# A change to a kernel

A Trainium2 kernel in Tile. Each change is traced through the code before it is run; then its result is given, and at the end why.

## The inputs

From the reference program:

~~~python
D_MODEL = 1024
BATCH = 1
SEQ = 1024
DEPTH = 1
M_HEADS = 4
M_QK = 128
M_V = 256
M_CHUNK = 128
A_HEADS = 8
A_DH = 64
A_DV = 2 * A_DH
Q_BLOCK = 128
ROPE_THETA = 10000.0
D_FF = 2816
CONV_W = 3
EPS = 1e-6
M_QK_W = M_HEADS * M_QK
M_V_W = M_HEADS * M_V
N_GATE = 4 * M_HEADS
A_QK_W = A_HEADS * 2 * A_DH
A_V_W = A_HEADS * A_DV
SPLITS = (M_QK_W, M_QK_W, M_V_W, M_V_W, N_GATE, A_QK_W, A_QK_W, A_V_W, D_MODEL, D_MODEL)
D_IN = sum(SPLITS)
kernel_name = "hybrid_mlstm_diffattn_convffn_encoder"
_first_inputs = setup_inputs
_narrow_inputs = setup_inputs
~~~

The reference program's inputs, by name, type and shape:

~~~text
x: float32 [1, 1024, 1024]
norm1: float32 [1, 1024]
w_in: float32 [1, 1024, 8208]
gate_bias: float32 [1, 16]
m_out_norm: float32 [1, 1024]
q_norm: float32 [1, 64]
k_norm: float32 [1, 64]
lam_q1: float32 [1, 64]
lam_k1: float32 [1, 64]
lam_q2: float32 [1, 64]
lam_k2: float32 [1, 64]
a_out_norm: float32 [1, 128]
p_a: float32 [1, 1024, 1024]
p_b: float32 [1, 1024, 1024]
w_o: float32 [1, 1024, 1024]
norm2: float32 [1, 1024]
w_up: float32 [1, 1024, 5632]
conv_w: float32 [1, 3, 1, 5632]
conv_b: float32 [1, 5632]
w_down: float32 [1, 2816, 1024]
~~~

## The kernel

This version passes the check below. Parts that the changes do not touch are left out, as marked.

~~~python
from contextlib import ExitStack
import numpy as np
import concourse.bass as bass
import concourse.tile as tile
from concourse import mybir
from concourse.masks import make_identity
from concourse._compat import with_exitstack
F32 = mybir.dt.float32
F32R = mybir.dt.float32r
AF = mybir.ActivationFunctionType
ALU = mybir.AluOpType
AX = mybir.AxisListType
PSUM = bass.MemoryType.PSUM
DRAM = bass.MemoryType.DRAM
P = 128
S = 1024
D = 1024
KT = D // P
NB = S // P
MH, MQK, MV = 4, 128, 256
AH, DH, DV = 8, 64, 128
DFF = 2816
NFF = DFF // P
EPS = 1e-6
LAM_INIT = 0.2
O_MQ, O_MK, O_MV, O_MO, O_MG = 0, 512, 1024, 2048, 3072
O_AQ, O_AK, O_AV, O_GA, O_GB = 3088, 4112, 5136, 6160, 7184
NEG = -1.0e30
MG = 4
NW = 4
NR = 1
HAG = ()
HAN = 4
PA = (0, 0, 0, 0, 0, 0, 1, 1)
PAW = 2
NH = 4
PRO = 4
LAST = (2, 2, 2, 2, 0, 0, 0, 0)
TURN0 = {1: (0,), 2: (2, 3)}
TURN1 = {1: (1,)}
def bc(ap, shape):
    return ap.broadcast_to(shape)
class Kern:
    def __init__(self, nc, tc, ctx, I):
        self.nc, self.tc, self.I = nc, tc, I
        self.wp = ctx.enter_context(tc.tile_pool(name="wp", bufs=1))
        self.cp = ctx.enter_context(tc.tile_pool(name="cp", bufs=1))
        self.dr = ctx.enter_context(tc.tile_pool(name="dr", bufs=1, space=DRAM))
        self.n = 0
        self.gst, self.ng, self.ny = {}, 0, 0
    def nm(self, s):
        self.n += 1
        return f"{s}_{self.n}"
    def psum(self, ctx, small, nbig=2):
        self.nbig = nbig
        self.pp = ctx.enter_context(self.tc.tile_pool(name=self.nm("pp"), bufs=1, space=PSUM, reuse_waits="tile"))
        self.sm = small
    def big(self, dt=F32):
        return self.pp.tile([P, 1024], dt, tag="big", bufs=self.nbig, name=self.nm("big"))
    def small(self, dt=F32, tag="sm"):
        return self.pp.tile([P, 512], dt, tag=tag, bufs=self.sm[tag], name=self.nm(tag))
    def split(self, hi, lo, src, lo_eng=None):
        self.nc.scalar.copy(hi, src)
        (lo_eng or self.nc.vector).tensor_tensor(lo, src, hi.bitcast(F32), op=ALU.subtract)
    def wgran(self, loads, lo_eng=None):
        nc = self.nc
        raw = self.wp.tile([P, 1024], F32, tag="wraw", bufs=NR, name=self.nm("wraw"))
        for view, src in loads:
            nc.sync.dma_start(view(raw), src)
        hi = self.wp.tile([P, 1024], F32R, tag="whi", bufs=NH, name=self.nm("whi"))
        lo = self.wp.tile([P, 1024], F32R, tag="wlo", bufs=NW, name=self.nm("wlo"))
        self.split(hi, lo, raw, lo_eng)
        return hi, lo
    def load_w(self, srcs, lo_eng=None):
        w = Weights(self, srcs, lo_eng)
        for g in range(2):
            w.load(g)
            w.make(g)
        return w
    def mm3(self, ps, a, b, start, stop, again=False):
        mm = self.nc.tensor.matmul
        mm(ps, a[0], b[0], start=start, stop=False, skip_group_check=again)
        mm(ps, a[0], b[1], start=False, stop=False, skip_group_check=again)
        mm(ps, a[1], b[0], start=False, stop=stop, skip_group_check=again)
    def proj_cm(self, ps, w, c0, x, half):
        for _ in self.proj_cm_g(ps, w, c0, x, half):
            pass
    def proj_cm_g(self, ps, w, c0, x, half):
        t = slice(half * 512, half * 512 + 512)
        for k in range(KT):
            wh, wl = w(k)
            self.mm3(ps, (wh[:, c0:c0 + P], wl[:, c0:c0 + P]),
                     (x[0][k][:, t], x[1][k][:, t]), k == 0, k == KT - 1)
            if k % 2 == 1:
                yield
    def proj_tm(self, ps, w, x, blk):
        for _ in self.proj_tm_g(ps, w, x, blk):
            pass
    def proj_tm_g(self, ps, w, x, blk):
        t = slice(blk * P, blk * P + P)
        for k in range(KT):
            self.mm3(ps, (x[0][k][:, t], x[1][k][:, t]), w(k), k == 0, k == KT - 1)
            if k % 4 == 3:
                yield
    def gate_w(self, gg):
        if gg not in self.gst and gg < 8:
            self.gst[gg] = self.load_w(self.gate_src(gg))
    def gate_src(self, gg):
        off = (O_GA, O_GB)[gg // 4] + (gg % 4) * 256
        return [self.I["w_in"][0][:, off:off + 256]]
    def gates(self, count, pool, ahead=False):
        for _ in range(count):
# ... lines 113 to 122 left out
            tg = pool.tile([P, 512], F32, tag="raw", bufs=2, name=self.nm("tg"))
            self.nc.scalar.activation(tg, ps, AF.Tanh, scale=0.5)
            self.nc.sync.dma_start(self.sig_d[gidx][m * P:(m + 1) * P, half * 512:half * 512 + 512], tg)
    def load_ha(self, rtile):
        self.ha = ([], [])
        for k in range(KT):
            self.ha[0].append(self.xs("hah", F32R))
            self.ha[1].append(self.xs("hal", F32R))
            raw = rtile(k)
            self.nc.sync.dma_start(raw, self.ha_d[k * P:(k + 1) * P, :])
            self.split(self.ha[0][k], self.ha[1][k], raw, self.nc.gpsimd if k in HAG else None)
    def early_ya(self, tg, wide):
        m = self.ny
        self.ny += 1
# ... lines 137 to 139 left out
        ps = self.big() if wide else None
        for half in range(2):
# ... lines 142 to 146 left out
class Weights:
    def __init__(self, K, srcs, lo_eng=None):
        self.K, self.srcs, self.lo_eng = K, srcs, lo_eng
        self.raw, self.gr = None, []
    def load(self, g):
        K = self.K
        self.raw = K.wp.tile([P, 1024], F32, tag="wraw", bufs=NR, name=K.nm("wraw"))
        off = 0
        for s in self.srcs:
            n = s.shape[-1]
            K.nc.sync.dma_start(self.raw.rearrange("p (k c) -> p k c", k=4)[:, :, off:off + n],
                                s[g * 512:(g + 1) * 512].rearrange("(k p) c -> p k c", p=P))
            off += n
    def make(self, g, after=None):
        K = self.K
        hi = K.wp.tile([P, 1024], F32R, tag="whi", bufs=NH, name=K.nm("whi"))
        lo = K.wp.tile([P, 1024], F32R, tag="wlo", bufs=NW, name=K.nm("wlo"))
        if after is None:
            K.split(hi, lo, self.raw, self.lo_eng)
        else:
            with K.tc.issue_after(after):
                K.split(hi, lo, self.raw, self.lo_eng)
        self.gr.append((hi.rearrange("p (k c) -> p k c", k=4), lo.rearrange("p (k c) -> p k c", k=4)))
    def __call__(self, k):
        h, l = self.gr[k // 4]
        return h[:, k % 4], l[:, k % 4]
def rstd_pow(K, out, ss, n, scr, width):
    K.nc.vector.tensor_scalar(scr, ss, 1.0 / n, EPS, op0=ALU.mult, op1=ALU.add)
    K.nc.gpsimd.tensor_tensor(out, scr, K.mhalf[:scr.shape[0], :width], op=ALU.pow)
def norm_transpose(K, xb, xT, gain, tmp, half, dst, psf):
    nc = K.nc
    xs = []
    for b4 in range(4):
        x = xb(half * 4 + b4)
        ss = tmp.tile([P, 2], F32, tag="nss", bufs=8, name=K.nm("nss"))
        junk, o = dst(x)
        nc.scalar.activation(junk, x, AF.Square, accum_out=ss[:, 0:1])
        r = tmp.tile([P, 1], F32, tag="nr", bufs=8, name=K.nm("nr"))
# ... lines 185 to 189 left out
        ps = psf(k)
        for b4 in range(4):
# ... lines 192 to 195 left out
def mlstm(K, xn, g1, gate_bias, ha_d):
    nc, tc, I = K.nc, K.tc, K.I
    w_in = I["w_in"][0]
    V, G, A, T = nc.vector, nc.gpsimd, nc.scalar, nc.tensor
    R = 36
    with tc.tile_pool(name="ml", bufs=1, reuse_waits="tile") as mp, ExitStack() as es:
        K.psum(es, {"pj": 2, "cr": 4}, 1)
        def row(tag="rA", bufs=None):
            return mp.tile([R, 1024], F32, tag="r4", bufs=9, name=K.nm("row"))
        def c8(name):
            return mp.tile([R, 8], F32, tag=name, name=name)
        mom = K.cp.tile([P, 8], F32, tag="mom", name="mom")
        nc.sync.dma_start(mom, I["m_out_norm"][0].rearrange("(k p) -> p k", p=P))
        V.tensor_scalar(mom, mom, 0.5, None, op0=ALU.mult)
        xv = I["x"][0]
        def load_x(half):
            r = []
            for b4 in range(4):
                blk = half * 4 + b4
                t = mp.tile([P, 1024], F32, tag="r4", bufs=9, name=K.nm("x"))
                nc.sync.dma_start(t, xv[blk * P:(blk + 1) * P, :])
                r.append(t)
            return r
        def norm(xs, half):
            norm_transpose(K, lambda blk: xs[blk % 4], xn, g1, mp, half,
                           lambda x: (K.big(), x), lambda k: K.small(tag="cr"))
        def project(h, first=False):
# ... lines 223 to 227 left out
            qT = mp.tile([P, 1024], F32, tag="qT", bufs=2, name=K.nm("qT"))
            kT = mp.tile([P, 1024], F32, tag="kT", bufs=1, name=K.nm("kT"))
            va = mp.tile([P, 8, MV + 1], F32, tag="va", bufs=2, name=K.nm("va"))
# ... lines 231 to 248 left out
            kt = mp.tile([P, 8, P], F32, tag="kt", bufs=2, name=K.nm("kt"))
# ... lines 250 to 257 left out
        graw = mp.tile([P, 8, 16], F32, tag="graw", name="graw")
        nc.sync.dma_start(graw, w_in[:, O_MG:O_MG + 16].rearrange("(k p) c -> p k c", p=P))
        gwh = K.wp.tile([P, 8, P], F32R, tag="whi", bufs=NH, name="gwh")
        gwl = K.wp.tile([P, 8, P], F32R, tag="wlo", bufs=NW, name="gwl")
        G.memset(gwh.bitcast(F32), 0.0)
        G.memset(gwl.bitcast(F32), 0.0)
        rb = mp.tile([R, 2], F32, tag="rb", name="rb")
# ... lines 265 to 273 left out
        for half in range(2):
# ... lines 275 to 279 left out
        def ch(r):
            return r.rearrange("p (c l) -> p c l", l=P)
        FW, BW = slice(0, 4), slice(32, 36)
# ... lines 283 to 285 left out
        for rows, pos in ((FW, 0), (BW, P - 1)):
# ... lines 287 to 290 left out
        A.activation(e, e, AF.Exp, scale=-1.0)
        A.activation(e, e, AF.Ln, bias=1.0)
        V.scalar_tensor_tensor(gf, gf, 0.0, e, op0=ALU.min, op1=ALU.subtract)
# ... lines 294 to 297 left out
        for t_ in (g, me, mn, mpv):
            G.memset(t_, 0.0)
        def scan(dst, a_, b_, rows, n, rev, op0, op1, init):
            s = slice(n - 1, None, -1) if rev else slice(0, n)
            V.tensor_tensor_scan(dst[rows, s], a_[rows, s], b_[rows, s], init, op0=op0, op1=op1)
        for rows, rev in ((FW, False), (BW, True)):
            scan(b, rst, gf, rows, 1024, rev, ALU.mult, ALU.add, 0.0)
        V.tensor_tensor(gi, gi, b, op=ALU.subtract)
        c = gi
        for rows, rev in ((FW, False), (BW, True)):
            scan(M, rneg, c, rows, 1024, rev, ALU.add, ALU.max, NEG)
        for rows, pos in ((FW, P - 1), (BW, 0)):
            V.tensor_copy(g[rows].rearrange("p (c o) -> p c o", o=1), ch(b)[rows, :, pos:pos + 1])
            V.tensor_copy(me[rows].rearrange("p (c o) -> p c o", o=1), ch(M)[rows, :, pos:pos + 1])
        V.tensor_tensor(ml, g, me, op=ALU.add)
        for rows, rev in ((FW, False), (BW, True)):
# ... lines 314 to 317 left out
        V.tensor_tensor(gm, g, mn, op=ALU.subtract)
        V.tensor_tensor(a1, gm, mpv, op=ALU.add)
        A.activation(a1, a1, AF.Exp)
        def b8(t_):
            return bc(t_.rearrange("p (c o) -> p c o", o=1), [R, 8, P])
        nu = M
        V.tensor_tensor(ch(nu), ch(M), b8(mpv), op=ALU.max)
        u_d = K.dr.tile([R, 1024], F32, tag="u_d", name="u_d")
        iw_d = K.dr.tile([R, 1024], F32, tag="iw_d", name="iw_d")
        a1_d = K.dr.tile([R, 8], F32, tag="a1_d", name="a1_d")
# ... lines 328 to 331 left out
        V.tensor_tensor(ch(iw), b8(mpv), ch(nu), op=ALU.subtract)
        A.activation(iw, iw, AF.Exp)
        G.dma_start(iw_d, iw)
        V.tensor_tensor(e2, b, nu, op=ALU.add)
        A.activation(e2, e2, AF.Exp, scale=-1.0)
        V.tensor_tensor(ch(e1), ch(c), b8(gm), op=ALU.add)
        A.activation(e1, e1, AF.Exp)
        cols = []
        for nme, r_ in (("cT", c), ("e1T", e1), ("e2T", e2)):
# ... lines 341 to 343 left out
            t_ = mp.tile([P, 8, R], F32, tag=nme, name=nme)
# ... lines 345 to 347 left out
        a1b = mp.tile([P, 2, 32], F32, tag="a1b", name="a1b")
# ... lines 349 to 351 left out
        def ogate(h):
            wo = K.load_w([w_in[:, O_MO + h * MV:O_MO + (h + 1) * MV]])
            t1 = mp.tile([P, 2, 1024], F32, tag="t1", bufs=1, name=K.nm("t1"))
            for cb in range(2):
                for half in range(2):
                    ps = K.small(tag="pj")
                    K.proj_cm(ps, wo, cb * P, xn, half)
                    A.activation(t1[:, cb, half * 512:half * 512 + 512], ps, AF.Tanh, scale=0.5)
            return t1
        def core(h, qT, kT, kt, va):
# ... lines 362 to 366 left out
            for d in range(2):
                rr = 32 * d + h
                pm = mp.tile([P, 1024], F32, tag="r4", bufs=9, name=K.nm("pm"))
# ... lines 370 to 377 left out
                qs = mp.tile([P, 1024], F32, tag="r4", bufs=9, name=K.nm("qs"))
                G.dma_start(qs, bc(iw_d[rr:rr + 1, :], [P, 1024]))
                G.tensor_tensor(qs, qT, qs, op=ALU.mult)
                kw = mp.tile([P, 8, P], F32, tag="r4", bufs=9, name=K.nm("kw"))
                V.tensor_tensor(kw, kt, bc(e1T[:, :, rr:rr + 1], [P, 8, P]), op=ALU.mult)
                dirs.append([pm, qs, kw, None])
            hs = mp.tile([P, 8, MV], F32, tag="hs", bufs=1, name=K.nm("hs"))
            junk = mp.tile([P, MV], F32, tag="mjunk", bufs=1, name=K.nm("mjunk"))
            for i in range(8):
                for d in range(2):
# ... lines 388 to 395 left out
                    if i < 7:
                        kv = K.small(tag="cr")
                        T.matmul(kv[:, :MV + 1], kw[:, j, :], va[:, j, :], start=True, stop=True)
                        Cn = mp.tile([P, MV + 1], F32, tag="C", bufs=4, name=K.nm("C"))
# ... lines 400 to 405 left out
                    dn = mp.tile([P, 2], F32, tag="dn", bufs=4, name=K.nm("dn"))
# ... lines 407 to 414 left out
                if i >= 4:
                    ss = mp.tile([P, 6], F32, tag="mss", bufs=4, name=K.nm("mss"))
# ... lines 417 to 422 left out
        def finish(h, hs, t1):
            for cb in range(2):
                for half in range(2):
                    t = slice(half * 512, half * 512 + 512)
                    ps = K.small(tag="cr")
                    for j in range(4):
                        T.transpose(ps[:, j * P:(j + 1) * P], hs[:, half * 4 + j, cb * P:(cb + 1) * P], K.ident)
                    V.tensor_scalar(t1[:, cb, t], t1[:, cb, t], 1.0, mom[:, 2 * h + cb:2 * h + cb + 1],
                                    op0=ALU.add, op1=ALU.mult)
                    V.tensor_tensor(t1[:, cb, t], t1[:, cb, t], ps, op=ALU.mult)
                nc.sync.dma_start(ha_d[(2 * h + cb) * P:(2 * h + cb + 1) * P, :], t1[:, cb, :])
# ... lines 434 to 442 left out
def attention(K, xn, hb_d):
    nc, tc, I = K.nc, K.tc, K.I
    w_in = I["w_in"][0]
    V, G, A, T = nc.vector, nc.gpsimd, nc.scalar, nc.tensor
    with tc.tile_pool(name="at", bufs=1, reuse_waits="tile") as ap, ExitStack() as es:
        K.psum(es, {"pj": 1, "po": 1, "pt": 2})
        aon = ap.tile([P, 1], F32, tag="aon", name="aon")
        nc.sync.dma_start(aon, I["a_out_norm"][0].rearrange("(p o) -> p o", o=1))
        V.tensor_scalar(aon, aon, 1.0 - LAM_INIT, None, op0=ALU.mult)
        lq = ap.tile([P, 4, DH], F32, tag="gq", name="lq")
        for j, nme in enumerate(("lam_q1", "lam_k1", "lam_q2", "lam_k2")):
            nc.sync.dma_start(lq[:, j, :], bc(I[nme], [P, DH]))
        lam = ap.tile([P, 4], F32, tag="lam", name="lam")
# ... lines 456 to 461 left out
        cos = ap.tile([P, 8, 32], F32, tag="cos", name="cos")
        sin = ap.tile([P, 8, 32], F32, tag="sin", name="sin")
        nc.sync.dma_start(cos, I["rope_cos"].rearrange("(b p) f -> p b f", p=P))
        nc.sync.dma_start(sin, I["rope_sin"].rearrange("(b p) f -> p b f", p=P))
        gq = ap.tile([P, 2, 2, DH], F32, tag="gq", name="gq")
# ... lines 467 to 473 left out
        QD, TD = 3, 2
        def later(n, f):
            pend.append([n, f])
        def tick():
            for p in list(pend):
                p[0] -= 1
                if p[0] <= 0:
                    pend.remove(p)
                    p[1]()
        def flush():
            while pend:
                tick()
        def src_v(hp):
            return [w_in[:, O_AV + hp * 256:O_AV + hp * 256 + 256]]
        def src_qk(h):
            return [w_in[:, O_AQ + h * 128:O_AQ + h * 128 + 128], w_in[:, O_AK + h * 128:O_AK + h * 128 + 128]]
        def load_v(hp, w=None):
            o = Obj()
            o.w = w or K.load_w(src_v(hp), G)
            o.v = [(ap.tile([P, 8, DV], F32R, tag="vh", bufs=3, name=K.nm("vh")),
                    ap.tile([P, 8, DV], F32R, tag="vl", bufs=3, name=K.nm("vl"))) for _ in range(2)]
            return o
        def v_piece(o, bp, tag="pj"):
            ps = K.small(tag=tag)
            for j in range(2):
                yield from K.proj_tm_g(ps[:, j * 256:(j + 1) * 256], o.w, xn, bp * 2 + j)
            raw = ap.tile([P, 512], F32, tag="raw", bufs=2, name=K.nm("raw"))
            A.copy(raw, ps)
            p3 = raw.rearrange("p (j v) -> p j v", j=2)
            for hh in range(2):
                t = slice(bp * 2, bp * 2 + 2)
                K.split(o.v[hh][0][:, t, :], o.v[hh][1][:, t, :], p3[:, :, hh * DV:(hh + 1) * DV])
        def load_qk(h, w=None):
            o = Obj()
            o.w = w or K.load_w(src_qk(h), G)
            o.q, o.k, o.st = [], [], {}
            return o
        def qk_piece(o, bp, tag="pj"):
# ... lines 512 to 514 left out
            raw = ap.tile([P, 512], F32, tag="raw", bufs=2, name=K.nm("raw"))
            A.copy(raw, ps)
            sq = ap.tile([P, 512], F32, tag="sq", bufs=1, name=K.nm("sq"))
# ... lines 518 to 521 left out
            ss = ap.tile([P, 24], F32, tag="qss", bufs=2, name=K.nm("qss"))
# ... lines 523 to 527 left out
            later(QD, lambda: qk_rope(o, bp, raw, sq, ss))
        def v4(t_):
            return t_.rearrange("p (b g f) -> p b g f", b=2, g=8)
        def v5(t_):
            return t_.rearrange("p (b g h f) -> p b g h f", b=2, g=4, h=2)
        def qk_rope(o, bp, m1, m2, ss):
# ... lines 534 to 540 left out
            st = ap.tile([P, 2, 8, DH], F32R, tag="st", bufs=2, name=K.nm("st"))
# ... lines 542 to 547 left out
        def qk_turn(o, bp):
# ... lines 549 to 551 left out
            q_ = ap.tile([P, 2, 256], F32R, tag="qst", bufs=5, name=K.nm("qst"))
            if bp % 2 == 0:
                o.k.append(ap.tile([P, 2, 2, 512], F32R, tag="kst", bufs=3, name=K.nm("kst")))
# ... lines 555 to 571 left out
        def soft(o, st, j):
            t = slice(j * P, (j + 1) * P)
            if j == 0:
                st.inv = ap.tile([P, 8], F32, tag="inv", bufs=3, name=K.nm("inv"))
            sm = ap.tile([P, 8], F32, tag="smx", bufs=3, name=K.nm("smx"))
# ... lines 577 to 583 left out
            for c_ in range(2):
                sp = sps[c_]
                V.tensor_reduce(sm[:, c_:c_ + 1], sp, op=ALU.max, axis=AX.X, negate=True)
                p_ = ap.tile([P, 1024], F32, tag=f"p{c_}", bufs=3 - 2 * c_, name=K.nm("p"))
# ... lines 588 to 594 left out
        def step(h, qp):
            st = Obj()
            st.h, st.qp, st.w = h, qp, []
            st.inv = None
            return st
        def av(st, hook):
# ... lines 601 to 604 left out
            def turn(kp):
                pt = K.small(tag="pt")
                for kk in range(2):
                    for j in range(2):
                        kb = kp * 2 + kk
                        T.transpose(pt[:, kk * 256 + j * P:kk * 256 + (j + 1) * P], st.w[j][:, kb * P:(kb + 1) * P], K.ident)
                wh = ap.tile([P, 512], F32R, tag="wTh", bufs=3, name=K.nm("wTh"))
                wl = ap.tile([P, 512], F32R, tag="wTl", bufs=3, name=K.nm("wTl"))
                K.split(wh, wl, pt)
                wT.append((wh, wl))
# ... lines 615 to 627 left out
            st.og = ap.tile([P, 256], F32, tag="og", bufs=2, name=K.nm("og"))
            A.copy(st.og, po)
            st.po = po
        def tail1(st):
            po, inv = st.po, st.inv
            for j in range(2):
                T.transpose(po[:, j * P:(j + 1) * P], st.og[:, j * P:(j + 1) * P], K.ident)
            for j in range(2):
                A.activation(st.og[:, j * P:(j + 1) * P], po[:, j * P:(j + 1) * P], AF.Square, accum_out=inv[:, 2 + j:3 + j])
            for j in range(2):
                V.scalar_tensor_tensor(inv[:, 4 + j:5 + j], inv[:, 2 + j:3 + j], inv[:, j:j + 1], inv[:, j:j + 1], op0=ALU.mult, op1=ALU.mult)
            rstd_pow(K, inv[:, 2:4], inv[:, 4:6], DV, inv[:, 6:8], 2)
        def tail2(st):
            po, inv = st.po, st.inv
            for j in range(2):
                t = slice(j * P, (j + 1) * P)
                V.tensor_scalar(st.og[:, t], po[:, t], inv[:, 2 + j:3 + j], inv[:, j:j + 1], op0=ALU.mult, op1=ALU.mult)
            for j in range(2):
                t = slice(j * P, (j + 1) * P)
                T.transpose(po[:, t], st.og[:, t], K.ident)
            oT = ap.tile([P, 256], F32, tag="oT", bufs=1, name=K.nm("oT"))
            A.activation(oT, po, AF.Copy, scale=aon)
            nc.sync.dma_start(hb_d[st.h * DV:(st.h + 1) * DV, st.qp * 256:st.qp * 256 + 256], oT)
        def run(g):
            for _ in g:
                tick()
        def both(g1, g2):
            live = [g1, g2]
            while live:
                for g in list(live):
                    if next(g, live) is live:
                        live.remove(g)
                    elif g is g2:
                        tick()
        on = vn = None
        wts = [None, None]
        def is_v(h):
            return h % 2 == 1 and h + 1 < AH
        def vtile():
            tag = ("vh", "vl")[K.ny % 2]
            t = ap.tile([P, 8, DV], F32R, tag=tag, bufs=3, name=K.nm("ya"))
            return t.bitcast(F32).rearrange("p k c -> p (k c)")
        def rtile(k):
            t = ap.tile([P, 8, DV], F32, tag=("vh", "vl")[k % 2], bufs=3, name=K.nm("hraw"))
            return t.rearrange("p k c -> p (k c)")
# ... lines 673 to 728 left out
        on = load_qk(1)
# ... lines 730 to 752 left out
        for _ in range(PAW):
            run(K.early_ya(vtile(), True))
        tail2(steps[-1])
def merge_ffn(K, ha_d, hb_d, out):
    nc, tc, I = K.nc, K.tc, K.I
    V, G, A, T = nc.vector, nc.gpsimd, nc.scalar, nc.tensor
    with tc.tile_pool(name="mf", bufs=1, reuse_waits="tile") as fp, ExitStack() as es:
        K.psum(es, {"sm": 4})
        bufs = {"wk": 2, "B": 16, "acc": 8}
        def g4(name, dt=F32, tag="A"):
            if tag == "A":
                return K.xs(name, dt)
            return fp.tile([P, 1024], dt, tag=tag, bufs=bufs[tag], name=K.nm(name))
        def h2(name, tag):
            return [g4(name + "h", F32R, tag) for _ in range(KT)], [g4(name + "l", F32R, tag) for _ in range(KT)]
        ya = [g4("ya", tag="acc") for _ in range(KT)]
# ... lines 769 to 771 left out
        def load_hb():
            k = len(hb[0])
            raw = g4("hraw", tag="wk")
            G.dma_start(raw, hb_d[k * P:(k + 1) * P, :])
            hb[0].append(g4("hbh", F32R, "B"))
            hb[1].append(g4("hbl", F32R, "B"))
            K.split(hb[0][k], hb[1][k], raw)
        y = None
        for gidx, (hx, pname) in enumerate(((K.ha, "p_a"), (hb, "p_b"))):
            if gidx == 1:
                while len(hb[0]) < KT:
                    load_hb()
                y = h2("y", "A")
            for cg in range(4):
                if gidx == 0 and K.ny >= 2 * cg + 2:
                    continue
                w = K.load_w([I[pname][0][:, cg * 256:cg * 256 + 256]])
                for cb in range(2):
# ... lines 790 to 794 left out
                    for half in range(2):
# ... lines 796 to 798 left out
                        if gidx == 0:
                            if len(hb[0]) < KT:
                                load_hb()
                            V.scalar_tensor_tensor(ya[m][:, t], tg[:, t], 1.0, ps, op0=ALU.add, op1=ALU.mult)
                        else:
                            V.scalar_tensor_tensor(tg[:, t], tg[:, t], 1.0, ps, op0=ALU.add, op1=ALU.mult)
                            V.tensor_tensor(tg[:, t], tg[:, t], ya[m][:, t], op=ALU.add)
                            K.split(y[0][m][:, t], y[1][m][:, t], tg[:, t])
        xv = I["x"][0]
        acc = []
        for blk in range(NB):
            a_ = g4("x1", tag="acc")
            nc.sync.dma_start(a_, xv[blk * P:(blk + 1) * P, :])
            acc.append(a_)
        g2 = fp.tile([P, KT], F32, tag="g2", name="g2")
        nc.sync.dma_start(g2, I["norm2"][0].rearrange("(k p) -> p k", p=P))
        pw = []
        def pair(k):
            if k % 2 == 0:
                pw.append(K.big())
            return pw[-1][:, k % 2 * 512:k % 2 * 512 + 512]
        def wo_piece(w, cg, b0):
            ps = K.small()
            for j in range(2):
                K.proj_tm(ps[:, j * 256:(j + 1) * 256], w, y, b0 + j)
            for j in range(2):
                a_ = acc[b0 + j][:, cg * 256:cg * 256 + 256]
                V.scalar_tensor_tensor(a_, ps[:, j * 256:(j + 1) * 256], 0.5, a_, op0=ALU.mult, op1=ALU.add)
        def wo(cg):
            return K.load_w([I["w_o"][0][:, cg * 256:cg * 256 + 256]])
# ... lines 829 to 833 left out
        up = Up(K, g4, acc, g2, fp)
        for i in range(2):
            for bp in range(2):
                wo_piece(ws[i], 2 + i, bp * 2)
        up.norm0([g4("nxs", tag="wk") for _ in range(2)] + [g4("nxs", tag="B") for _ in range(2)], pair)
        for i in range(2):
            for bp in range(2):
                wo_piece(ws[i], 2 + i, 4 + bp * 2)
        es.close()
        K.psum(es, {"sm": 8}, 0)
        up.run()
        down(K, g4, up, out)
class Up:
    def __init__(self, K, g4, acc, g2, fp):
        self.K, self.g4, self.acc, self.g2 = K, g4, acc, g2
        self.I = K.I
        nc = K.nc
        self.cw = fp.tile([P, 3, 44], F32, tag="cw", name="cw")
        self.cb = fp.tile([P, 44], F32, tag="cb", name="cb")
# ... lines 853 to 855 left out
        self.x1_d = K.dr.tile([S, D], F32, tag="x1_d", name="x1_d")
        self.h_d = K.dr.tile([DFF, S], F32, tag="h_d", name="h_d")
        self.A = {}
        self.fp = fp
    def block(self, name, kk, tag):
        if kk % 2 == 0:
            self.A.setdefault(name, []).append([self.g4("A" + name, F32R, tag) for _ in range(2)])
        h, l = self.A[name][kk // 2]
        t = slice(kk % 2 * 512, kk % 2 * 512 + 512)
        return h[:, t], l[:, t]
    def rows(self, half, scr):
        K, nc = self.K, self.K.nc
        out = []
        for b4 in range(4):
            blk = half * 4 + b4
            x, o = self.acc[blk], scr[b4]
            nc.gpsimd.dma_start(self.x1_d[blk * P:(blk + 1) * P, :], x)
            ss = self.fp.tile([P, 2], F32, tag="nss", bufs=8, name=K.nm("nss"))
            nc.scalar.activation(o, x, AF.Square, accum_out=ss[:, 0:1])
            r = self.fp.tile([P, 1], F32, tag="nr", bufs=8, name=K.nm("nr"))
            rstd_pow(K, r, ss[:, 0:1], D, ss[:, 1:2], 1)
            nc.vector.tensor_scalar(o, x, r, None, op0=ALU.mult)
            out.append(o)
        return out
    def turn(self, xs, k, ps):
        for b4 in range(4):
            self.K.nc.tensor.transpose(ps[:, b4 * P:(b4 + 1) * P], xs[b4][:, k * P:(k + 1) * P], self.K.ident)
    def norm0(self, scr, psf):
        nc, G, V = self.K.nc, self.K.nc.gpsimd, self.K.nc.vector
        xs = self.rows(0, scr)
        self.f = []
        for kk in range(4):
            f = self.g4("f", tag="B")
            for i, name in enumerate(("11", "12")):
                k = kk + 4 * i
                ps = psf(2 * kk + i)
                self.turn(xs, k, ps)
                h, l = self.block(name, kk, "B")
                t = slice(i * 512, i * 512 + 512)
                nc.scalar.activation(h, ps, AF.Copy, scale=self.g2[:, k:k + 1])
                V.tensor_scalar(f[:, t], ps, self.g2[:, k:k + 1], None, op0=ALU.mult)
                G.tensor_tensor(l, f[:, t], h.bitcast(F32), op=ALU.subtract)
            self.f.append(f)
    def norm1(self):
        K, nc, G, V = self.K, self.K.nc, self.K.nc.gpsimd, self.K.nc.vector
        xs = self.rows(1, [self.g4("nxs") for _ in range(4)])
        f2s = []
        def turns(kk):
            f2 = self.g4("f2", tag="wk")
            f2s.append(f2)
            for i in range(2):
                k = kk + 4 * i
                ps = K.small()
                self.turn(xs, k, ps)
                t = slice(i * 512, i * 512 + 512)
                if i == 1:
                    self.b22 = self.block("22", kk, "A" if kk < 2 else "B")
                    nc.scalar.activation(self.b22[0], ps, AF.Copy, scale=self.g2[:, k:k + 1])
                V.tensor_scalar(f2[:, t], ps, self.g2[:, k:k + 1], None, op0=ALU.mult)
                if i == 1:
                    V.tensor_tensor(self.b22[1], f2[:, t], self.b22[0].bitcast(F32), op=ALU.subtract)
        def sums(kk):
            f, f2 = self.f[kk], f2s[kk]
            a11, a12, a21, a22 = f[:, :512], f[:, 512:], f2[:, :512], f2[:, 512:]
            V.tensor_tensor(a22, a21, a22, op=ALU.add)
            V.tensor_tensor(a21, a11, a21, op=ALU.subtract)
            V.tensor_tensor(a11, a22, a11, op=ALU.subtract)
            V.tensor_tensor(a12, a12, a11, op=ALU.subtract)
            for n, (name, v) in enumerate((("S2", a11), ("S1", a22), ("S3", a21), ("S4", a12))):
                h, l = self.block(name, kk, "B" if kk >= 2 and n == 0 else "A")
                K.split(h, l, v, G if n % 2 else V)
        turns(0)
        sums(0)
        turns(1)
        sums(1)
        turns(2)
        turns(3)
        sums(2)
        sums(3)
    ORDER = (("X", "11", 0, 0), ("Y", "12", 0, 1), ("X", "S2", 1, 0), ("Z", "S1", 1, 1),
             ("X", "S3", 2, 0), ("Z", "S4", 2, 1), ("X", "22", 3, 0))
    def load(self, j):
        K = self.K
        w_up = self.I["w_up"][0]
        rs = []
        for g in range(2):
            r = self.g4("ur", tag="B").rearrange("p (k c) -> p k c", k=4)
            for i in range(2):
                c0 = i * DFF + j * P
                K.nc.sync.dma_start(r[:, :, i * P:(i + 1) * P],
                                    w_up[g * 512:(g + 1) * 512, c0:c0 + P].rearrange("(k p) c -> p k c", p=P))
            rs.append(r)
        u = {"b11": rs[0][:, :, :P], "b12": rs[0][:, :, P:], "b21": rs[1][:, :, :P], "b22": rs[1][:, :, P:], "w": []}
        return u
    def prep(self, u):
        K, V, G = self.K, self.K.nc.vector, self.K.nc.gpsimd
        def pair(*blocks):
            h = K.wp.tile([P, 1024], F32R, tag="whi", bufs=NH, name=K.nm("uh"))
            l = K.wp.tile([P, 1024], F32R, tag="wlo", bufs=NW, name=K.nm("ul"))
            for n, v in enumerate(blocks):
                t = slice(n * 512, n * 512 + 512)
                K.split(h[:, t].rearrange("p (k c) -> p k c", k=4), l[:, t].rearrange("p (k c) -> p k c", k=4), v, G)
            u["w"].append((h, l))
        pair(u["b11"], u["b21"])
        yield
        t = K.wp.tile([P, 1024], F32, tag="wraw", bufs=NR, name=K.nm("ut"))
        t3, t2 = (t[:, i * 512:i * 512 + 512].rearrange("p (k c) -> p k c", k=4) for i in range(2))
        V.tensor_tensor(t3, u["b22"], u["b12"], op=ALU.subtract)
        V.tensor_tensor(u["b12"], u["b12"], u["b11"], op=ALU.subtract)
        V.tensor_tensor(t2, u["b22"], u["b12"], op=ALU.subtract)
        pair(t2, u["b12"])
        yield
        pair(t3, u["b22"])
        yield
        V.tensor_tensor(u["b21"], u["b21"], t2, op=ALU.subtract)
        pair(u["b21"])
        yield
    def product(self, u, n, ps, start, stop):
        _, a, tile_, slot = self.ORDER[n]
        h, l = u["w"][tile_]
        for kk in range(4):
            c = slice(slot * 512 + kk * P, slot * 512 + kk * P + P)
            t = slice(kk % 2 * 512, kk % 2 * 512 + 512)
            ah, al = self.A[a][kk // 2]
            self.K.mm3(ps, (h[:, c], l[:, c]), (ah[:, t], al[:, t]), start and kk == 0, stop and kk == 3, n not in (1,))
    def first(self, u):
        K, nc, V, A = self.K, self.K.nc, self.K.nc.vector, self.K.nc.scalar
        u["X"], Y = K.small(), K.small()
        self.product(u, 0, u["X"], True, True)
        u["s"] = self.g4("s", tag="wk")
        u["ua"], u["ug"] = self.g4("u", tag="acc"), self.g4("u", tag="acc")
        A.copy(u["s"][:, :512], u["X"])
        self.product(u, 1, Y, True, True)
        V.tensor_tensor(u["ua"][:, :512], Y, u["s"][:, :512], op=ALU.add)
    def rest(self, u, nxt):
        K, nc, V, A = self.K, self.K.nc, self.K.nc.vector, self.K.nc.scalar
        X, Z = u["X"], K.small()
        step = lambda: next(nxt, None) if nxt else None
        self.product(u, 2, X, False, True)
        A.copy(u["s"][:, 512:], X)
        self.product(u, 3, Z, True, True)
        z = self.g4("z", tag="wk")
        A.copy(z[:, :512], Z)
        step()
        self.product(u, 4, X, False, True)
        V.tensor_tensor(u["ug"][:, 512:], X, z[:, :512], op=ALU.add)
        self.product(u, 5, Z, False, True)
        V.tensor_tensor(u["ug"][:, :512], Z, u["s"][:, 512:], op=ALU.add)
        step()
        self.product(u, 6, X, False, True)
        A.copy(u["ua"][:, 512:], X)
        step()
    def conv(self, u, j):
        V, A = self.K.nc.vector, self.K.nc.scalar
        c = self.g4("cv", tag="acc")
        A.activation(c, u, AF.Identity, bias=self.cb[:, j:j + 1], scale=self.cw[:, 1, j:j + 1])
        V.scalar_tensor_tensor(c[:, 1:], u[:, :1023], self.cw[:, 0, j:j + 1], c[:, 1:], op0=ALU.mult, op1=ALU.add)
        V.scalar_tensor_tensor(c[:, :1023], u[:, 1:], self.cw[:, 2, j:j + 1], c[:, :1023], op0=ALU.mult, op1=ALU.add)
        return c
    def finish(self, u, j):
        nc = self.K.nc
        g = self.conv(u["ug"], NFF + j)
        nc.scalar.activation(g, g, AF.Gelu_apprx_tanh)
        a = self.conv(u["ua"], j)
        nc.gpsimd.tensor_tensor(a, a, g, op=ALU.mult)
        nc.gpsimd.dma_start(self.h_d[j * P:(j + 1) * P, :], a)
    def run(self):
        us, ps = [self.load(0), self.load(1)], []
        ps = [self.prep(u) for u in us]
        next(ps[0])
        self.first(us[0])
        self.norm1()
        next(ps[0]), next(ps[0]), next(ps[0])
        for j in range(NFF):
            u = us[j]
            if j:
                self.first(u)
            if j + 1 < NFF:
                next(ps[j + 1])
            if j:
                self.finish(us[j - 1], j - 1)
            if j + 2 < NFF:
                us.append(self.load(j + 2))
                ps.append(self.prep(us[-1]))
            self.rest(u, ps[j + 1] if j + 1 < NFF else None)
        self.finish(us[-1], NFF - 1)
def down(K, g4, up, out):
    nc, V = K.nc, K.nc.vector
    w_dn = K.I["w_down"][0]
    for th in range(2):
        ps = [[K.small() for _ in range(2)] for _ in range(4)]
        tt = slice(th * 512, th * 512 + 512)
        for kp in range(NFF // 2):
# ... lines 1049 to 1053 left out
            for i in range(2):
# ... lines 1055 to 1057 left out
                wh = K.wp.tile([P, 1024], F32R, tag="whi", bufs=NH, name=K.nm("dh"))
                wl = K.wp.tile([P, 1024], F32R, tag="wlo", bufs=NW, name=K.nm("dl"))
# ... lines 1060 to 1065 left out
        for b4 in range(4):
# ... lines 1067 to 1078 left out
def encoder_block(ctx, tc, I, out):
    nc = tc.nc
    K = Kern(nc, tc, ctx, I)
    K.ident = K.cp.tile([P, P], F32, tag="ident", name="ident")
    make_identity(nc, K.ident)
    K.identr = K.cp.tile([P, P], F32R, tag="identr", name="identr")
    nc.scalar.copy(K.identr, K.ident)
    K.mhalf = K.cp.tile([P, 8], F32, tag="mhalf", name="mhalf")
    nc.vector.memset(K.mhalf, -0.5)
    g1 = K.cp.tile([P, KT], F32, tag="g1", name="g1")
    nc.sync.dma_start(g1, I["norm1"][0].rearrange("(k p) -> p k", p=P))
    ha_d = K.dr.tile([D, S], F32, tag="ha_d", name="ha_d")
    hb_d = K.dr.tile([D, S], F32, tag="hb_d", name="hb_d")
    sig_d = [K.dr.tile([D, S], F32, tag=f"sig{i}", name=f"sig{i}") for i in range(2)]
    ya_d = K.dr.tile([D, S], F32, tag="ya_d", name="ya_d")
    xv = I["x"][0]
    stop = I.get("_stop")
    with tc.tile_pool(name="xp", bufs=1, reuse_waits="tile") as xp:
        K.sig_d, K.ha_d, K.ya_d = sig_d, ha_d, ya_d
        K.xs = lambda name, dt=F32: xp.tile([P, 1024], dt, tag="X", bufs=16, name=K.nm(name))
        K.xn = xn = [[K.xs("xn", F32R) for k in range(KT)] for i in range(2)]
# ... lines 1100 to 1108 left out
_INS = ["x", "norm1", "w_in", "gate_bias", "m_out_norm", "q_norm", "k_norm", "lam_q1", "lam_k1", "lam_q2",
        "lam_k2", "a_out_norm", "p_a", "p_b", "w_o", "norm2", "w_up", "conv_w", "conv_b", "w_down"]
def rope_const():
    pos = np.arange(S, dtype=np.float32)
    inv = np.float32(10000.0) ** (-np.arange(0, DH, 2, dtype=np.float32) / np.float32(DH))
    ang = pos[:, None] * inv[None, :].astype(np.float32)
    cos, sin = np.cos(ang).astype(np.float32), np.sin(ang).astype(np.float32)
    return cos, sin
def kernel(**inputs):
# ... lines 1118 to 1120 left out
    arrays, I = {}, {}
    data = {n: np.ascontiguousarray(inputs[n]) for n in _INS}
    data["rope_cos"], data["rope_sin"] = rope_const()
    for name, a in data.items():
        arrays[f"in_{name}_dram"] = a
        I[name] = nc.dram_tensor(f"in_{name}_dram", a.shape, mybir.dt.from_np(a.dtype), kind="ExternalInput").ap()
    out = nc.dram_tensor("out_dram", (1, S, D), F32, kind="ExternalOutput").ap()
# ... lines 1128 to 1132 left out
~~~

## The check

Each version is built for the chip and then run in the instruction-level simulator with its race detector on. The run must end, and the outputs must be finite and agree with the reference within bounds. A version can fail by a data race, a semaphore race, a deadlock, NaN or inf, wrong values, a read of memory that it has not written, or a refusal by the build. The simulator fills memory that was never written with NaN and refuses most reads of bytes that still belong to an earlier tile. Tile gives a tile its slot at its first write; tiles of one tag take their slots in the order in which the code first writes them, while other ready work may be reordered; a deadlock over slots is found when the kernel is built.

## Change 1, to the kernel above

~~~diff
--- before.py
+++ after.py
@@ -781,7 +781,9 @@
             if gidx == 1:
                 while len(hb[0]) < KT:
                     load_hb()
-                y = h2("y", "A")
+                yt = [[[g4("y", F32R) for _ in range(KT // 2)] for _ in range(2)] for _ in range(2)]
+                y = [[[yt[p][half][k // 2][:, k % 2 * 512:k % 2 * 512 + 512] for half in range(2)]
+                      for k in range(KT)] for p in range(2)]
             for cg in range(4):
                 if gidx == 0 and K.ny >= 2 * cg + 2:
                     continue
@@ -803,7 +805,7 @@
                         else:
                             V.scalar_tensor_tensor(tg[:, t], tg[:, t], 1.0, ps, op0=ALU.add, op1=ALU.mult)
                             V.tensor_tensor(tg[:, t], tg[:, t], ya[m][:, t], op=ALU.add)
-                            K.split(y[0][m][:, t], y[1][m][:, t], tg[:, t])
+                            K.split(y[0][m][half], y[1][m][half], tg[:, t])
         xv = I["x"][0]
         acc = []
         for blk in range(NB):
@@ -820,7 +822,8 @@
         def wo_piece(w, cg, b0):
             ps = K.small()
             for j in range(2):
-                K.proj_tm(ps[:, j * 256:(j + 1) * 256], w, y, b0 + j)
+                half, b = divmod(b0 + j, 4)
+                K.proj_tm(ps[:, j * 256:(j + 1) * 256], w, [[t_[half] for t_ in p_] for p_ in y], b)
             for j in range(2):
                 a_ = acc[b0 + j][:, cg * 256:cg * 256 + 256]
                 V.scalar_tensor_tensor(a_, ps[:, j * 256:(j + 1) * 256], 0.5, a_, op0=ALU.mult, op1=ALU.add)
@@ -839,6 +842,7 @@
         for i in range(2):
             for bp in range(2):
                 wo_piece(ws[i], 2 + i, 4 + bp * 2)
+        up.ahead()
         es.close()
         K.psum(es, {"sm": 8}, 0)
         up.run()
@@ -869,12 +873,15 @@
         for b4 in range(4):
             blk = half * 4 + b4
             x, o = self.acc[blk], scr[b4]
-            nc.gpsimd.dma_start(self.x1_d[blk * P:(blk + 1) * P, :], x)
+            nc.sync.dma_start(self.x1_d[blk * P:(blk + 1) * P, :], x)
             ss = self.fp.tile([P, 2], F32, tag="nss", bufs=8, name=K.nm("nss"))
             nc.scalar.activation(o, x, AF.Square, accum_out=ss[:, 0:1])
             r = self.fp.tile([P, 1], F32, tag="nr", bufs=8, name=K.nm("nr"))
             rstd_pow(K, r, ss[:, 0:1], D, ss[:, 1:2], 1)
-            nc.vector.tensor_scalar(o, x, r, None, op0=ALU.mult)
+            if half == 1 and b4 % 2 == 0:
+                nc.scalar.activation(o, x, AF.Copy, scale=r)
+            else:
+                nc.vector.tensor_scalar(o, x, r, None, op0=ALU.mult)
             out.append(o)
         return out
     def turn(self, xs, k, ps):
@@ -885,53 +892,61 @@
         xs = self.rows(0, scr)
         self.f = []
         for kk in range(4):
-            f = self.g4("f", tag="B")
+            f = self.g4("f", tag="acc")
             for i, name in enumerate(("11", "12")):
                 k = kk + 4 * i
                 ps = psf(2 * kk + i)
                 self.turn(xs, k, ps)
-                h, l = self.block(name, kk, "B")
+                h, l = self.block(name, kk, "A")
                 t = slice(i * 512, i * 512 + 512)
-                nc.scalar.activation(h, ps, AF.Copy, scale=self.g2[:, k:k + 1])
-                V.tensor_scalar(f[:, t], ps, self.g2[:, k:k + 1], None, op0=ALU.mult)
-                G.tensor_tensor(l, f[:, t], h.bitcast(F32), op=ALU.subtract)
+                gk = self.g2[:, k:k + 1]
+                nc.scalar.activation(h, ps, AF.Copy, scale=gk)
+                V.scalar_tensor_tensor(l, ps, gk, h.bitcast(F32), op0=ALU.mult, op1=ALU.subtract)
+                nc.scalar.activation(f[:, t], ps, AF.Copy, scale=gk)
             self.f.append(f)
-    def norm1(self):
-        K, nc, G, V = self.K, self.K.nc, self.K.nc.gpsimd, self.K.nc.vector
-        xs = self.rows(1, [self.g4("nxs") for _ in range(4)])
-        f2s = []
-        def turns(kk):
-            f2 = self.g4("f2", tag="wk")
-            f2s.append(f2)
-            for i in range(2):
-                k = kk + 4 * i
-                ps = K.small()
-                self.turn(xs, k, ps)
-                t = slice(i * 512, i * 512 + 512)
-                if i == 1:
-                    self.b22 = self.block("22", kk, "A" if kk < 2 else "B")
-                    nc.scalar.activation(self.b22[0], ps, AF.Copy, scale=self.g2[:, k:k + 1])
-                V.tensor_scalar(f2[:, t], ps, self.g2[:, k:k + 1], None, op0=ALU.mult)
-                if i == 1:
-                    V.tensor_tensor(self.b22[1], f2[:, t], self.b22[0].bitcast(F32), op=ALU.subtract)
-        def sums(kk):
-            f, f2 = self.f[kk], f2s[kk]
-            a11, a12, a21, a22 = f[:, :512], f[:, 512:], f2[:, :512], f2[:, 512:]
-            V.tensor_tensor(a22, a21, a22, op=ALU.add)
-            V.tensor_tensor(a21, a11, a21, op=ALU.subtract)
-            V.tensor_tensor(a11, a22, a11, op=ALU.subtract)
-            V.tensor_tensor(a12, a12, a11, op=ALU.subtract)
-            for n, (name, v) in enumerate((("S2", a11), ("S1", a22), ("S3", a21), ("S4", a12))):
-                h, l = self.block(name, kk, "B" if kk >= 2 and n == 0 else "A")
-                K.split(h, l, v, G if n % 2 else V)
-        turns(0)
-        sums(0)
-        turns(1)
-        sums(1)
-        turns(2)
-        turns(3)
-        sums(2)
-        sums(3)
+    def norm1a(self):
+        self.xs1 = self.rows(1, [self.g4("nxs", tag="B") for _ in range(4)])
+    def norm1b(self):
+        K, nc = self.K, self.K.nc
+        self.f2, self.p22 = [], []
+        for kk in range(4):
+            if kk % 2 == 0:
+                f2 = self.g4("f2", tag="wk")
+            ps = K.small()
+            self.turn(self.xs1, kk, ps)
+            v = f2[:, kk % 2 * 512:kk % 2 * 512 + 512]
+            nc.scalar.activation(v, ps, AF.Copy, scale=self.g2[:, kk:kk + 1])
+            self.f2.append(v)
+            ps = K.small()
+            self.turn(self.xs1, kk + 4, ps)
+            self.p22.append(ps)
+    def norm1c(self):
+        K, nc, V = self.K, self.K.nc, self.K.nc.vector
+        S1 = []
+        for kk in range(4):
+            if kk % 2 == 0:
+                s1 = self.g4("S1", tag="B")
+            f, a21 = self.f[kk], self.f2[kk]
+            v = s1[:, kk % 2 * 512:kk % 2 * 512 + 512]
+            gk = self.g2[:, 4 + kk:5 + kk]
+            V.scalar_tensor_tensor(v, self.p22[kk], gk, a21, op0=ALU.mult, op1=ALU.add)
+            V.tensor_tensor(a21, f[:, :512], a21, op=ALU.subtract)
+            V.tensor_tensor(f[:, :512], v, f[:, :512], op=ALU.subtract)
+            K.split(*self.block("S2", kk, "A"), f[:, :512])
+            S1.append(v)
+        for kk in range(4):
+            K.split(*self.block("S1", kk, "A"), S1[kk])
+        for kk in range(4):
+            gk = self.g2[:, 4 + kk:5 + kk]
+            h, l = self.block("22", kk, "B")
+            nc.scalar.activation(h, self.p22[kk], AF.Copy, scale=gk)
+            V.scalar_tensor_tensor(l, self.p22[kk], gk, h.bitcast(F32), op0=ALU.mult, op1=ALU.subtract)
+        for kk in range(4):
+            K.split(*self.block("S3", kk, "B"), self.f2[kk])
+        for kk in range(4):
+            f = self.f[kk]
+            V.tensor_tensor(f[:, 512:], f[:, 512:], f[:, :512], op=ALU.subtract)
+            K.split(*self.block("S4", kk, "B"), f[:, 512:])
     ORDER = (("X", "11", 0, 0), ("Y", "12", 0, 1), ("X", "S2", 1, 0), ("Z", "S1", 1, 1),
              ("X", "S3", 2, 0), ("Z", "S4", 2, 1), ("X", "22", 3, 0))
     def load(self, j):
@@ -947,22 +962,26 @@
             rs.append(r)
         u = {"b11": rs[0][:, :, :P], "b12": rs[0][:, :, P:], "b21": rs[1][:, :, :P], "b22": rs[1][:, :, P:], "w": []}
         return u
-    def prep(self, u):
+    def prep(self, u, early=False):
         K, V, G = self.K, self.K.nc.vector, self.K.nc.gpsimd
+        lo = V if early else G
         def pair(*blocks):
             h = K.wp.tile([P, 1024], F32R, tag="whi", bufs=NH, name=K.nm("uh"))
             l = K.wp.tile([P, 1024], F32R, tag="wlo", bufs=NW, name=K.nm("ul"))
             for n, v in enumerate(blocks):
                 t = slice(n * 512, n * 512 + 512)
-                K.split(h[:, t].rearrange("p (k c) -> p k c", k=4), l[:, t].rearrange("p (k c) -> p k c", k=4), v, G)
+                K.split(h[:, t].rearrange("p (k c) -> p k c", k=4), l[:, t].rearrange("p (k c) -> p k c", k=4), v, lo)
             u["w"].append((h, l))
         pair(u["b11"], u["b21"])
-        yield
+        if not early:
+            yield
         t = K.wp.tile([P, 1024], F32, tag="wraw", bufs=NR, name=K.nm("ut"))
         t3, t2 = (t[:, i * 512:i * 512 + 512].rearrange("p (k c) -> p k c", k=4) for i in range(2))
         V.tensor_tensor(t3, u["b22"], u["b12"], op=ALU.subtract)
         V.tensor_tensor(u["b12"], u["b12"], u["b11"], op=ALU.subtract)
         V.tensor_tensor(t2, u["b22"], u["b12"], op=ALU.subtract)
+        if early:
+            yield
         pair(t2, u["b12"])
         yield
         pair(t3, u["b22"])
@@ -978,29 +997,32 @@
             t = slice(kk % 2 * 512, kk % 2 * 512 + 512)
             ah, al = self.A[a][kk // 2]
             self.K.mm3(ps, (h[:, c], l[:, c]), (ah[:, t], al[:, t]), start and kk == 0, stop and kk == 3, n not in (1,))
-    def first(self, u):
+    def first(self, u, s=None):
         K, nc, V, A = self.K, self.K.nc, self.K.nc.vector, self.K.nc.scalar
         u["X"], Y = K.small(), K.small()
         self.product(u, 0, u["X"], True, True)
-        u["s"] = self.g4("s", tag="wk")
+        if s is None:
+            u["s"] = self.g4("s", tag="wk")
+            s = u["s"][:, :512]
         u["ua"], u["ug"] = self.g4("u", tag="acc"), self.g4("u", tag="acc")
-        A.copy(u["s"][:, :512], u["X"])
+        A.copy(s, u["X"])
         self.product(u, 1, Y, True, True)
-        V.tensor_tensor(u["ua"][:, :512], Y, u["s"][:, :512], op=ALU.add)
+        V.tensor_tensor(u["ua"][:, :512], Y, s, op=ALU.add)
     def rest(self, u, nxt):
         K, nc, V, A = self.K, self.K.nc, self.K.nc.vector, self.K.nc.scalar
         X, Z = u["X"], K.small()
         step = lambda: next(nxt, None) if nxt else None
         self.product(u, 2, X, False, True)
-        A.copy(u["s"][:, 512:], X)
+        z = self.g4("z", tag="wk")
+        s2 = u["s"][:, 512:] if "s" in u else z[:, 512:]
+        A.copy(s2, X)
         self.product(u, 3, Z, True, True)
-        z = self.g4("z", tag="wk")
         A.copy(z[:, :512], Z)
         step()
         self.product(u, 4, X, False, True)
         V.tensor_tensor(u["ug"][:, 512:], X, z[:, :512], op=ALU.add)
         self.product(u, 5, Z, False, True)
-        V.tensor_tensor(u["ug"][:, :512], Z, u["s"][:, 512:], op=ALU.add)
+        V.tensor_tensor(u["ug"][:, :512], Z, s2, op=ALU.add)
         step()
         self.product(u, 6, X, False, True)
         A.copy(u["ua"][:, 512:], X)
@@ -1019,18 +1041,25 @@
         a = self.conv(u["ua"], j)
         nc.gpsimd.tensor_tensor(a, a, g, op=ALU.mult)
         nc.gpsimd.dma_start(self.h_d[j * P:(j + 1) * P, :], a)
+    def ahead(self):
+        self.us = [self.load(0), self.load(1)]
+        self.ps = [self.prep(u, True) for u in self.us[:1]] + [self.prep(self.us[1])]
+        for p in self.ps:
+            next(p)
     def run(self):
-        us, ps = [self.load(0), self.load(1)], []
-        ps = [self.prep(u) for u in us]
-        next(ps[0])
-        self.first(us[0])
-        self.norm1()
+        us, ps = self.us, self.ps
+        self.norm1a()
+        s = self.g4("s", tag="wk")
+        self.first(us[0], s[:, :512])
+        self.norm1b()
+        self.first(us[1], s[:, 512:])
+        self.norm1c()
         next(ps[0]), next(ps[0]), next(ps[0])
         for j in range(NFF):
             u = us[j]
-            if j:
+            if j > 1:
                 self.first(u)
-            if j + 1 < NFF:
+            if 0 < j < NFF - 1:
                 next(ps[j + 1])
             if j:
                 self.finish(us[j - 1], j - 1)
~~~

### Trace

1. Hunks in order.
- `y`: 16 tiles of tag X, now `yt[p][half][k//2]`, one half per tile.
- The split target and `wo_piece` index `y` by half.
- `up.ahead()` is added before `es.close()`: four "B" tiles, two whi/wlo pairs, one wraw.
- `rows`: the x1_d DMA moves to sync; some scalings move to ScalarE.
- `norm0`: `f` moves to "acc"; blocks 11 and 12 move to X; `l` comes from PSUM.
- `norm1` becomes a/b/c: nxs in B, f2 in wk, four live PSUM `p22`, s1 in B, S2/S1 in X, 22/S3/S4 in B.
- `prep(early)`, `first(s)`, `rest` (`s2`), `ahead` and `run` are reordered.

2. `y` indexing. The write is `y[p][m][half]`, 512 wide, matching `tg[:, t]`. The read for b0+j=5 gives half 1, b=1, and `x[0][k][:, 128:256]`, token block 5. b0+j=7 gives columns 384:512, inside the view. The indices agree.

3. Tag X, 16 slots, while `y` is written. At m=0 the four tiles yt[p][half][0] are taken; by m=6 all 16 are taken. `K.ha` is read only by gidx 0 and early_ya, so it is finished. At norm0, is there room for blocks 11 and 12 (2 names × 2 pairs × 2 = 8 tiles)? The half-0 tiles (8) are last read by `wo_piece(ws[i], 2 + i, bp * 2)`, before norm0. Lines 829 to 833 are left out, but they precede this. Exactly 8 are free. S2 and S1 need 8 more, and the half-1 tiles end at the wo_pieces before `ahead`. The total is 16 of 16, which fits.

4. Tag "acc", 8 slots, holding 8 `x1` tiles. norm0 needs 4 for `f`. acc[0..3] are last read in `rows(0)`, which writes into `scr`, so four slots come free and `f` takes them. acc[4..7] end in norm1a. `first(us[0])` writes ua0 and `first(us[1])` writes ua1; ug is first written in `rest`. Live in norm1c: 4 f, ua0, ua1 = 6. `f` ends in norm1c. rest(0) adds ug0. At j=1, finish(0) adds two cv, giving ua0, ug0, ua1, cv, cv = 5, within 8.

5. Tag "B", 16 slots. hb is finished after gidx 1. The two norm0 nxs end with the turns.
- `ahead`: 4 ur (u0 two, u1 two).
- norm1a: 4 nxs, total 8, freed by the norm1b transposes.
- norm1c: 2 s1, total 6, which end after the S1 splits.
- 22, S3 and S4 add 4 each, 12 permanent. With 4 ur this is 16.

The last S4 tiles need the s1 and nxs slots, all released by earlier code. `load(2)` at j=0 needs u0's ur, last read by `pair(u["b21"])` in the third `next(ps[0])`. That leaves 4 rotating slots, enough for two loads in flight, provided that pair can be written.

6. Tag "wk", 2 slots. `s` is written in first(0), and the first f2 is written at kk=0 of norm1b: 2 live. The second f2 is written at kk=2 by `nc.scalar.activation(v, ps, AF.Copy, ...)`. Which slot does it get?
- The first f2 is read in norm1c up to `K.split(*self.block("S3", kk, "B"), self.f2[kk])`.
- `s` is written again in `self.first(us[1], s[:, 512:])` and read by `V.tensor_tensor(u["ua"][:, :512], Y, s, ...)`.

first(us[1]) comes after norm1b in the code, but it does not read f2, and Tile may reorder ready work. So it can run early if its resources exist.

7. Those resources.
- Weights `w[0]` of u1 are made in `ahead`. Blocks 11 and 12 come from norm0.
- The PSUM tag "sm" has 8 banks, with first writes in code order: X0, Y0, a0, p0, a1, p1, a2, p2, a3, p3, X1, Y1. So X1 follows p3.
- X0 is held until rest(0). Y0 is freed by its add. a0 and a1 are freed by copies into the first f2.
- a2 and a3 are read only by copies into the second f2, which is waiting for a slot.
- p0 to p3 are held until norm1c.

Held: X0, p0, p1, a2, p2, a3, p3 = 7 banks. X1 takes the eighth, and `A.copy(s, u["X"])` writes s[:, 512:]. X1 stays until rest(1). Y1 needs a ninth bank.

8. Can another release break this? A cycle so far runs: Y1 needs a bank, a2 needs the second f2, which needs `s`, which needs Y1's add. The possible ways out:
- p0 is last read by the 22 step at kk=0, `activation(h, p22[0])` and the `scalar_tensor_tensor` into `l`. These need B tiles for block 22. In B's first-write order these come after the second s1, which is first written at kk=2 by `V.scalar_tensor_tensor(v, self.p22[kk], gk, a21, ...)`. That instruction reads `self.f2[2]`, the blocked tile. So p0 and p1 are not freed.
- The first f2 ends at the S3 splits for kk=0 and 1. Their B tiles come after block 22's, so they are blocked by the same s1.
- X0 ends in rest(0), whose product 2 needs S2 for kk=2 and 3, which derive from the second f2.

No path frees a bank or a wk slot. The cycle is Y1 → PSUM bank → a2's reader → wk slot → `s` → the add on Y1.

9. The build reaches this point only if `ahead` schedules. whi has NH=4. The wo weights `ws[0..1]` take 2 granules each, and are released by the last wo_pieces. `ahead` takes two pairs, with one wraw `t`, which u0 holds. The PSUM pool swap follows `ahead`, which touches no PSUM. Nothing blocks there.

10. Later places, briefly.
- whi: u0.w0 is freed after first(0) and u1.w0 after first(1). u0's three further pairs then fit.
- Generator counts: ps[0] has 4 yields, 1 in `ahead` and 3 in `run`. ps[1] has 1 in `ahead` and 3 steps in rest(0). `0 < j` skips the extra call.
- Early `prep` overwrites b12 only after `t3` has read it.
- Operands: each new `scalar_tensor_tensor` has one PSUM tensor input. `s2` falls back to `z[:, 512:]`, which is written before it is read.
- Algebra: S1=a21+a22, S3=a11−a21, S2=S1−a11, S4=a12−S2, as in the old `sums`.

11. Weighing. The values, indices and the X, acc, B and whi counts close. The slot cycle in steps 6 to 8 rests on printed constants (`"wk": 2`, `{"sm": 8}`) and on first-write order within a tag, so it holds on every schedule. It should be found when the kernel is built, before any simulation, so a deadlock is expected.

Verdict before the run: it deadlocks (chance of passing: 6 in 100).

### Result

The version deadlocked.

~~~text
DeadlockException: Deadlock detected!
Tile uh_2161_14561 (needed by I-14563, InstTensorCopy from kernel.py::63) is waiting for a slot of tag 'whi' of pool 'wp' (bufs=4); all of that tag's slots are held by uh_2094_14279, uh_2150_14506, uh_2152_14512, uh_2154_14519.
Tile f2_2119_14375 (needed by I-14381, InstActivation from kernel.py::918) is waiting for a slot of tag 'wk' of pool 'mf' (bufs=2); all of that tag's slots are held by f2_2114_14352, s_2109_14321.
Tile sm_2125_14399 (needed by I-14415, InstMatmult from kernel.py::82) is waiting for a slot of tag 'sm' of pool 'pp_2096' (bufs=8); all of that tag's slots are held by sm_2110_14322, sm_2116_14359, sm_2118_14370, sm_2120_14376, sm_2121_14382, sm_2122_14387, sm_2123_14393, sm_2124_14398.
If the tiles on a line above must be live at the same time, raise bufs= for their tag or give some of them another tag.
  line 1157, in kernel: with tile.TileContext(nc, schedule_with_timeline_sim=True) as tc:
~~~

## Trying a fix

Steps 6 to 8 hold: sm_2125 (Y1) lacks a bank, sm_2120 (a2) waits for f2_2119, and f2_2114 and s_2109 fill 'wk'. uh_2161 is downstream: uh_2094, unit 1's first pair, awaits Y1's product. Moving s_2109 to "acc" frees a slot without raising bufs.

~~~diff
--- before.py
+++ after.py
@@ -1050,5 +1050,5 @@
         us, ps = self.us, self.ps
         self.norm1a()
-        s = self.g4("s", tag="wk")
+        s = self.g4("s", tag="acc")
         self.first(us[0], s[:, :512])
         self.norm1b()
~~~

Both f2 tiles now fit in "wk", so a2 and a3 drain and Y1 finds a bank. In "acc", norm1a releases the last x1 tiles; four f, s, ua0 and ua1 make 7 of 8, and even ug0 makes 8. Unit 1's first product then frees uh_2094. No space is added. The remaining risk is a later B, whi or simulation fault that the deadlock hid; the recounted totals make passing likely. Chance of passing: 85 in 100.

The patched version passed the check.

The run confirms that moving the shared `s` to "acc" cures the cycle for the check; it was not run on a chip. The forecast's "Unit 1's first product then frees uh_2094" is wrong: `first` reads that pair again in `self.product(u, 1, Y, True, True)`, so the second product frees it. The patch costs one "acc" slot until `first(us[1], ...)` has added. The early second `first` stays, and no other printed place needs the move.

## Why change 1 failed

A tile that waits for a slot also stalls whatever must be drained into it, here PSUM banks. Tiles of one tag are first written in code order, the check's stated rule, so `Y` cannot take a bank ahead of the transposes before it.

In the kernel before the change `s` also sat in "wk", but there each `f2` could be freed by its own `sums(kk)`, so the one slot beside `s` sufficed.

On a chip. The build stops while the instructions are being ordered, so no program exists and nothing reaches a chip.

The trace in hindsight. Steps 6 to 8 decided it: they hold, and the build's lists of the holders of "sm" and "wk" match their counts.

Step 10 has the `whi` releases right but did not foresee the wait that the stuck `first(us[1], ...)` causes there; the patched version keeps those lines. Step 3 (readers of `K.ha`, the earlier `wo_piece` calls) and step 9 (`ws` granules) rested in part on left-out lines. The pass shows that X, "B" and `whi` close and that the values agree. It also shows that "acc", counted in step 4 without `s`, has room for it.

To carry over. When a change lengthens a tile's life across other stages or keeps PSUM tiles open, count the live tiles per tag against `bufs` in first-write order. For a full tag, follow each holder's last reader to see whether it waits, through its inputs, through a slot of any tag or behind an earlier first write in a tag's order, on the tile that lacks a slot.
